# A change to a kernel

A Trainium2 kernel in raw Bass. Each change is traced through the code before it is run; then its result is given, and at the end why.

## The inputs

From the reference program:

~~~python
D_MODEL = 1024
BATCH = 1
SEQ = 512
DEPTH = 1
HEAD_DIM = 64
ATT_GROUPS = ((128, 1), (512, 4), (2048, 16))
HEADS_PER_GROUP = 4
N_ATT_HEADS = HEADS_PER_GROUP * len(ATT_GROUPS)
ATT_WIDTH = N_ATT_HEADS * HEAD_DIM
ATT_MERGED = HEADS_PER_GROUP * HEAD_DIM
BLK = 128
POOL_WINDOWS = (2, 4, 8, 16)
POOL_GROUP_WIDTH = 3 * D_MODEL // 16
POOL_WIDTH = POOL_GROUP_WIDTH * len(POOL_WINDOWS)
D_FF = 4 * D_MODEL
N_IN = 3 * ATT_WIDTH + POOL_WIDTH + 2 * D_MODEL
NORM_EPS = 1e-6
ALIBI_MAX_BIAS = 8.0
RET_W = 3 * D_MODEL // 8
RET_HEADS = RET_W // HEAD_DIM
HGRN_W = 3 * D_MODEL // 8
HGRN_HEADS = HGRN_W // HEAD_DIM
HGRN_DK = HEAD_DIM
GLA_W = D_MODEL // 4
GLA_HEADS = GLA_W // HEAD_DIM
GLA_DK = HEAD_DIM // 2
GLA_QK = GLA_HEADS * GLA_DK
GLA_GATE_RANK = 16
GLA_TAU = 16.0
D_MIX = RET_W + HGRN_W + GLA_W
CHUNK = 64
ROPE_BASE = 10000.0
EPS = 1e-6
F_MIN = 1e-30
N_GROUPS = 4
EXPERTS_PER_GROUP = 8
N_EXPERTS = N_GROUPS * EXPERTS_PER_GROUP
TOP_K_INNER = 2
N_MOD = 6
def setup_inputs(seed=0):
    out = dict(first_inputs(seed))
    for name, value in second_inputs(seed + 1).items():
        if name != "x":
            out[name + "_2"] = value
    return out
def setup_inputs(seed=0):
    import zlib
    import numpy as np
    out = dict(_drawn_inputs(seed))
    spreads = {}
    factors = {'norm_mix_g': 3.695,
     'norm_mlp_g': 2.948,
     'norm_mix_2': 6.343,
     'norm_ffn_2': 4.684,
     'ret_norm_2': 8.0,
     'hgrn_norm_2': 8.0,
     'gla_ba_2': 7.512,
     'gla_norm_2': 8.0,
     'router_group_b_2': 35.589,
     'router_expert_b_2': 22.605,
     'norm_final_2': 8.824}
    for name, (base, spread) in spreads.items():
        noise = np.random.default_rng([zlib.crc32(name.encode()), seed]).standard_normal(out[name].shape)
        drawn = base * np.exp(spread * noise) if base else spread * noise
        out[name] = jnp.asarray(drawn.astype(out[name].dtype))
    for name, factor in factors.items():
        out[name] = (out[name] * factor).astype(out[name].dtype)
    return out
~~~

## The kernel

This version passes the check below. Parts that the changes do not touch are left out, as marked.

~~~python
import numpy as np
import concourse.bass as bass
from concourse import mybir
from contextlib import ExitStack
F32 = mybir.dt.float32
F32R = mybir.dt.float32r
I32 = mybir.dt.int32
U32 = mybir.dt.uint32
ACT = mybir.ActivationFunctionType
ALU = mybir.AluOpType
AX = mybir.AxisListType
P = 128
S = 512
D = 1024
NC = S // P
# ... lines 16 to 19 left out
A0 = 0
# ... lines 21 to 33 left out
N_EXP = 32
N_GROUP, PER_GROUP = 4, 8
N_LOG = N_GROUP + N_EXP
BLOCK = 64
# ... lines 38 to 42 left out
OVER_AT = 16
# ... lines 44 to 49 left out
NEG = -1.0e30
# ... lines 51 to 57 left out
HALF = D // 2
KP = 6
def build(nc, t):
    ctx = ExitStack()
    with ctx:
# ... lines 63 to 79 left out
        EXP = sb("experts", [P, RING - 2, E_UNIT])
        X = sb("x", [P, NC, D])
        IDN = sb("ident", [P, P])
        COLS = sb("cols", [P, 72])
        SS = sb("sumsq", [P, 8])
# ... lines 85 to 89 left out
        PS = ctx.enter_context(nc.psum_tensor("ps", [P, 8, 512], F32))
        def ar(off, n, rows=P):
            return AR[0:rows, off:off + n]
# ... lines 93 to 134 left out
        EXPF = EXP[:, :, :].rearrange("p x n -> p (x n)")
        SCORES = [EXPF[:, 16384:18944], EXPF[:, 18944:21504], ar(8192, 2560)]
        MASK = EXPF[:, 21504:22528].bitcast(U32).rearrange("p (l s) -> p l s", l=8)
        OB = ar(19968, 512)
        DT = EXPF[:, 22528:24576].rearrange("p (b h s) -> p b h s", b=2, h=2)
        RET = [EXPF[:, 13824:16384], ar(17408, 2560)]
        GT = EXPF[:, 10752:12288].rearrange("p (a s) -> p a s", a=3)
        TOT = EXPF[:, 28672:30720].rearrange("p (a s) -> p a s", a=4)
        SQT = ar(20480, 512)
        RD = SS[:, 0:8]
# ... lines 145 to 147 left out
        IDXG, IDXS = ar(13080, 52).bitcast(U32), ar(13132, 52).bitcast(U32)
# ... lines 149 to 152 left out
        ROW_F = ar(13312, 1024)
# ... lines 154 to 158 left out
        H2 = EXPF[:, 16384:20480].rearrange("p (c n) -> p c n", c=NC)
        XTR = EXPF[:, 20480:22528].rearrange("p (b k n) -> p b k n", b=2, k=KD)
        JHOT, BHOT = ar(18432, 512).rearrange("p (x j) -> p x j", x=8), ar(18944, 512).rearrange("p (x a e) -> p x a e", x=8, a=2)
        ECMP = ar(18432, 20 * N_EXP, 1).rearrange("p (b e) -> p b e", b=20)
        NBC = ar(19072, 224).rearrange("p (e n) -> p e n", e=N_EXP)
# ... lines 164 to 175 left out
        OHS, POS = ar(20240, 160).rearrange("p (c e) -> p c e", e=N_EXP), ar(20400, 160).rearrange("p (c e) -> p c e", e=N_EXP)
# ... lines 177 to 184 left out
        XG = ar(14336, 1536).rearrange("p (b n) -> p b n", b=3)
        XT = ar(15872, 1024).rearrange("p (b n) -> p b n", b=2)
        YB = ar(16896, 1024).rearrange("p (b n) -> p b n", b=2)
        SGM, HR = ar(17920, 128), ar(18048, 128)
# ... lines 189 to 194 stand in the diff
        hi_ready, lo_ready, unit_done = sem("hi_ready"), sem("lo_ready"), sem("unit_done")
        const_in = sem("const_in")
        stored = sem("stored")
        dve_link, pool_link = sem("dve_link"), sem("pool_link")
# ... lines 199 to 212 left out
        norm_sq, norm_rs, norm_xn, norm_tr, norm_ft, norm_hi, norm_lo = [
            sem("norm_" + x) for x in ("sq", "rstd", "scaled", "transposed", "gained", "hi", "lo")]
        def squares(act, j, added, count):
            for c in range(NC):
# ... lines 217 to 220 left out
                act.activation(XN[:, c, :], X[:, c, :], ACT.Square, accum_out=SS[:, c:c + 1]).then_inc(norm_sq, 1)
        def norm_bank(j, k):
            return k if j < 2 else 4 + k % 4
        def norm_act(act, j, chunks, gain=None):
            if chunks:
                act.wait_ge(norm_rs, RS_MIX)
            for c in chunks:
                act.activation(XN[:, c, :], X[:, c, :], ACT.Copy, scale=SS[:, 4 + c:5 + c]).then_inc(norm_xn, 1)
            for k in range(KD):
                act.wait_ge(norm_tr, KD * j + k + 1)
                src = PS[:, norm_bank(j, k), :]
                if gain is not None:
                    act.activation(UH[:, k, :], src, ACT.Copy, scale=COLS[:, gain + k:gain + k + 1]).then_inc(norm_hi, 1)
                else:
                    act.activation(UH[:, k, :], src, ACT.Identity, scale=MODC[:, 8 + k:9 + k], bias=MODC[:, k:k + 1]).then_inc(norm_hi, 1)
        RS_MIX = 4 * NC + 2
        def norm_pool_chunk(pool, j, c):
            pool.wait_ge(norm_sq, NC * j + c + 1)
            pool.tensor_scalar(SS[:, c:c + 1], SS[:, c:c + 1], 1.0 / D, EPS, ALU.mult, ALU.add).then_inc(norm_rs, 1)
            pool.wait_ge(norm_rs, 2 * (NC * j + c) + 1)
            pool.tensor_tensor(SS[:, 4 + c:5 + c], SS[:, c:c + 1], COLS[:, 60:61], ALU.pow).then_inc(norm_rs, 1)
        def norm_pool(pool, j):
            pool.wait_ge(norm_sq, NC * j + NC)
            pool.tensor_scalar(SS[:, 0:4], SS[:, 0:4], 1.0 / D, EPS, ALU.mult, ALU.add).then_inc(norm_rs, 1)
            pool.wait_ge(norm_rs, RS_MIX - 1)
            pool.tensor_tensor(SS[:, 4:8], SS[:, 0:4], COLS[:, 60:64], ALU.pow).then_inc(norm_rs, 1)
        def norm_pe_chunks(pe, j):
            for c in range(NC):
                pe.wait_ge(norm_xn, NC * j + c + 1)
                for k in range(KD):
# ... lines 251 to 253 left out
                    for x in range(c + 1) if late else (c,):
                        last = pe.transpose(PS[:, k, x * P:(x + 1) * P], XN[:, x, k * P:(k + 1) * P], IDN[:, :])
                    if c == NC - 1:
                        last.then_inc(norm_tr, 1)
        def norm_pe(pe, j):
            pe.wait_ge(norm_xn, NC * j + NC)
            for k in range(KD):
# ... lines 261 to 263 left out
                for c in range(NC):
                    last = pe.transpose(PS[:, b, c * P:(c + 1) * P], XN[:, c, k * P:(k + 1) * P], IDN[:, :])
                last.then_inc(norm_tr, 1)
        def norm_scale(dve, j, chunks):
            for c in chunks:
                dve.wait_ge(norm_rs, 2 * (NC * j + c) + 2)
                dve.tensor_scalar(XN[:, c, :], X[:, c, :], SS[:, 4 + c:5 + c], None, ALU.mult).then_inc(norm_xn, 1)
        def norm_dve(dve, j, gain=None):
            for k in range(KD):
                dve.wait_ge(norm_hi, KD * j + k + 1)
                src, hi = PS[:, norm_bank(j, k), :], UH[:, k, :].bitcast(F32)
                if gain is not None:
                    dve.scalar_tensor_tensor(UL[:, k, :], src, COLS[:, gain + k:gain + k + 1], hi, ALU.mult, ALU.subtract).then_inc(norm_lo, 1)
# ... lines 277 to 309 left out
        def tokens(pe, slot, src, ks, bank, chunk, start, stop):
# ... lines 311 to 324 left out
        pooled, nfb_in, pool_hi, pool_lo = sem("pooled"), sem("final_gain_in"), sem("pool_hi"), sem("pool_lo")
# ... lines 326 to 350 left out
        moe_in, wr, logits = [sem(x) for x in ("moe_in", "router_weights", "logits")]
        xr_tr, xr_a, xr_d, h2_d = [sem(x) for x in ("router_x_transposed", "router_x_first", "router_x_last", "h2_scaled")]
        rt_arg, rt_exp = sem("route_arg"), sem("route_exp")
        route_mm, jb_d, route_d, idx_d = [sem("route_" + x) for x in ("mm", "onehots", "experts", "idx")]
        hd_out, xg_in = sem("h2_out"), [sem(f"x_in{x}") for x in range(3)]
        xt_tr, xt_cp, ht_tr, ht_cp = sem("x_transposed"), sem("x_copied"), sem("h_transposed"), sem("h_copied")
        m_sig, m_hid, y_cp = [sem("expert_" + x) for x in ("sig", "hid", "y")]
# ... lines 358 to 361 left out
        xg_zero = sem("x_zeroed")
        over_step, over_x, over_y, over_in = [sem("overflow_" + x) for x in ("steps", "x_in", "y_out", "weights_in")]
        y_out, chunk_in = [sem("y_out0"), sem("y_out1")], [sem(f"chunk_in{c}") for c in range(NC)]
        fin_x, fin_d = sem("final_x"), sem("final_done")
# ... lines 366 to 417 left out
        def _(sp):
            sp.dma_start(X[:, 0, :], t["x"][:, 0, :]).then_inc(chunk_in[0], 16)
            sp.dma_start(COLS[:, :], t["cols"]).then_inc(const_in, 16)
            sp.dma_start(X[:, 2, :], t["x"][:, 2, :]).then_inc(chunk_in[2], 16)
            sp.dma_start(IDN[:, :], t["ident"]).then_inc(const_in, 16)
# ... lines 423 to 425 left out
            sp.dma_start(BIAS, t["bias"]).then_inc(late_in, 16)
# ... lines 427 to 463 left out
            def expert_part(b, part, signal):
                w = slice(UNIT * part, UNIT * part + UNIT)
# ... lines 466 to 470 left out
            sp.dma_start(GMB, t["mod_row"][0, 0:D].partition_broadcast(P)).then_inc(gm_in, 16)
# ... lines 472 to 482 left out
            def expert_weights(b):
                slot, e = place(b) % RING, t["w_exp"][b, :, :]
                before = place(b) - RING
                if before == OVER_AT:
                    sp.wait_ge(over_step, STEPS * n + 10)
                    before = None
                elif before > OVER_AT:
# ... lines 490 to 492 left out
                for part in range(2):
                    w = slice(UNIT * part, UNIT * part + UNIT)
# ... lines 495 to 498 left out
            for r, cols in ((1, MODC[:, 0:8]), (2, MODC[:, 8:16])):
                sp.dma_start(cols, t["mod_row"][0, D * r:D * r + D].rearrange("(k p) -> p k", p=P), allow_slow_non_contiguous=True).then_inc(moe_in, 16)
            sp.dma_start(WR, t["w_router"]).then_inc(moe_in, 16)
            sp.dma_start(ROUTE, t["route_consts"]).then_inc(moe_in, 16)
            sp.dma_start(B_LOG, t["b_router"].partition_broadcast(P)).then_inc(moe_in, 16)
            sp.dma_start(IOTA, t["iota"]).then_inc(moe_in, 16)
            for h in range(2):
                sp.dma_start(GH[64 * h:64 * h + 64, :], t["mod_row"][0, 3 * D + HALF * h:3 * D + HALF * h + HALF].partition_broadcast(64)).then_inc(moe_in, 16)
            sp.dma_start(ROW_F, t["norm_final_2"].partition_broadcast(P)).then_inc(moe_in, 16)
# ... lines 508 to 530 left out
            for b in range(RING, OVER_AT):
                expert_weights(b)
            sp.wait_ge(route_d, 1)
            n = sp.value_load(NRI, min_val=1, max_val=OVER)
            with sp.Fori(0, n) as j:
                e = sp.value_load(EBI[0:1, bass.ds(j, 1)], min_val=0, max_val=N_EXP - 1)
                sp.wait_ge(over_step, STEPS * j + 10)
# ... lines 538 to 555 stand in the diff
            if n >= 2:
                act.wait_ge(att_o, n - 1)
            act.activation(PTB[:, n % 2, 0:nb, :], PS[:, 2:4, :].rearrange("p b (c n) -> p (b c) n", c=4)[:, 0:nb, :],
                           ACT.Copy).then_inc(att_p, 1)
        def pair_out(act, n):
# ... lines 561 to 570 left out
        def _(act):
            for c in (1, 3):
                act.dma_start(X[:, c, :], t["x"][:, c, :]).then_inc(chunk_in[c], 16)
            act.wait_ge(const_in, 16 * NCONST)
            squares(act, 0, None, 0)
# ... lines 576 to 586 stand in the diff
                split_hi(act, 0, n // 2, n % 2)
                act.wait_ge(unit_done, n + 1)
                j, b = n - B0, 2 * (n % 2)
                if j % 3 == 0:
                    act.activation(QK[:, 2 * j:2 * j + 2, :], PS[:, b:b + 2, :], ACT.Copy).then_inc(z_out, 1)
# ... lines 592 to 603 left out
            for a in range(KP):
                act.wait_ge(mix_mm, 1) if a < 3 else act.wait_ge(unit_done, E0)
                act.activation(VH[:, a, :], PS[:, a, :], ACT.Copy, scale=COLS[:, 8 + a:9 + a]).then_inc(mix_out, 1)
# ... lines 607 to 613 left out
            for n, (g, q, cs) in enumerate(steps):
                act.wait_ge(att_m, n + 1)
                for c in cs:
                    for hh in range(2):
                        col = st_col(g, q, hh)
                        e = scored(n, hh, c, 0 if c else 1, 2)
                        act.activation(e, e, ACT.Exp, bias=ST[:, c, col:col + 1], accum_out=ST[:, c, col + 4:col + 5]).then_inc(att_e, 1)
# ... lines 621 to 657 left out
            act.activation(CA[:, :], COLS[:, 24:32], ACT.Sigmoid).then_inc(c_act, 1)
# ... lines 659 to 678 left out
            for c in range(NC):
                act.wait_ge(mo_add, 29 + c)
                act.activation(XN[:, c, :], X[:, c, :], ACT.Square, accum_out=SS[:, c:c + 1]).then_inc(br_sq, 1)
            squares(act, 2, x2_d, 0)
            norm_act(act, 2, range(NC))
            for n in range(H0, I0):
                split_hi(act, 0, n // 2, n % 2)
                if n == H0 + 1:
# ... lines 687 to 689 left out
                    act.activation(SINS, TRG[:, 2, :], ACT.Sin, scale=COLS[:, 53:54]).then_inc(trig, 1)
                    act.activation(COS, TRG[:, 3, :], ACT.Sin).then_inc(trig, 1)
                if n % 2:
                    h = (n - H0) // 2
                    act.wait_ge(unit_done, n + 1)
                    for c in (0, 2):
                        act.activation(V2[:, c:c + 2, HALF * h:HALF * h + HALF], PS[:, 4 * h + c:4 * h + c + 2, :], ACT.Copy).then_inc(z2_out, 1)
# ... lines 697 to 708 left out
            for n in range(J0 + 3, J0 + 6):
# ... lines 710 to 718 left out
                act.activation(HK[:, j, :], PS[:, 2 * (n % 2) + 1, :], ACT.Sigmoid, scale=-1.0).then_inc(hsig, 1)
# ... lines 720 to 722 left out
            act.activation(GQ, PS[:, 0, :], ACT.Copy, scale=float(np.float32(32.0 ** -0.5))).then_inc(z2_out, 1)
# ... lines 724 to 731 left out
            act.activation(GT[:, 0, :], PS[:, 7, :], ACT.Identity, bias=COLS[:, 51:52]).then_inc(ga_f, 1)
# ... lines 733 to 735 left out
            act.activation(GT[:, 1, :], GT[:, 1, :], ACT.Exp, scale=-1.0).then_inc(ga_f, 1)
            act.wait_ge(ga_f, 3)
            act.activation(GT[:, 1, :], GT[:, 1, :], ACT.Ln, bias=1.0).then_inc(ga_f, 1)
            act.wait_ge(ga_f, 5)
            act.activation(GF, GT[:, 2, :], ACT.Exp, scale=1.0 / 16.0).then_inc(ga_f, 1)
            def evict(i):
# ... lines 742 to 745 left out
                act.activation(SQT, PS[:, 6, :], ACT.Square).then_inc(hn_sq, 1)
            def root(i):
                act.wait_ge(hn_mm, 2 * i + 1)
                act.activation(RD, PS[:, 7, 0:S:64], ACT.Sqrt, bias=COLS[:, 58:59]).then_inc(hn_rt, 1)
# ... lines 750 to 783 left out
            def x_first(c):
                act.wait_ge(xr_tr, c + 1)
# ... lines 786 to 788 left out
            def square(c):
                act.wait_ge(wo2_add, 5 + c)
                act.activation(H2[:, c, :], X[:, c, :], ACT.Square, scale=D ** -0.5, accum_out=SS[:, c:c + 1]).then_inc(norm_sq, 1)
            def h2_row(c):
                act.wait_ge(norm_rs, RS_MIX + 2 * c + 2)
                act.activation(H2[:, c, :], X[:, c, :], ACT.Copy, scale=SS[:, 4 + c:5 + c]).then_inc(h2_d, 1)
# ... lines 795 to 816 left out
            for b in range(OVER_AT):
                gate(b, b % 2)
            act.wait_ge(route_d, 1)
            n = act.value_load(NRI, min_val=1, max_val=OVER)
            with act.Fori(0, n) as j:
                act.wait_ge(over_step, STEPS * j + (STEPS + 4))
                act.activation(SGM, PS[:, 1, 0:P], ACT.Sigmoid).then_inc(over_step, 1)
# ... lines 824 to 831 stand in the diff
            dve.wait_ge(const_in, 16 * NCONST)
            norm_scale(dve, 0, range(NC))
            dve.wait_ge(hi_ready, 1)
            dve.tensor_tensor(WL[:, 0, :], RAW[:, 0, :], WH[:, 0, :].bitcast(F32), ALU.subtract).then_inc(lo_ready, 1)
            norm_dve(dve, 0, 0)
            for n in range(A0, B0):
# ... lines 838 to 841 left out
            for n in range(C0, D0):
                split_lo(dve, 0, n // 2, n % 2)
                if n == C0:
                    dve.wait_ge(pooled, 1)
                    for a, r0, r1, g in pieces:
# ... lines 847 to 852 stand in the diff
                dve.wait_ge(mix_out, a + 1)
                dve.scalar_tensor_tensor(VL[:, a, :], PS[:, a, :], COLS[:, 8 + a:9 + a], VH[:, a, :].bitcast(F32),
                                         ALU.mult, ALU.subtract).then_inc(mixed_lo, 1)
            dve.wait_ge(late_in, 16 * NLATE)
            link.inc(dve.memset(SBUFS[:, 0, 0:4:2, 0:P], NEG))
            link(dve.memset(ST, 0.0))
            for n, (g, q, cs) in enumerate(steps):
# ... lines 860 to 862 left out
                if g == 0:
# ... lines 864 to 869 left out
                    else:
                        for hh in range(2):
                            last = dve.scalar_tensor_tensor(sums[:, hh, :, :], PS[:, hh, :].rearrange("p (c k) -> p c k", c=2), 0.125,
                                                            tab[:, hh, :].unsqueeze(1).broadcast_to([P, 2, 256]), ALU.mult, ALU.add)
                            link.inc(last)
                        link.wait()
                else:
# ... lines 877 to 879 left out
                    for hh in range(2):
                        last = dve.scalar_tensor_tensor(sums[:, hh, :, :], PS[:, hh, :].rearrange("p (c k) -> p c k", c=4), 0.125,
                                                        tab[:, hh, :].unsqueeze(1).broadcast_to([P, NC, P]), ALU.mult, ALU.add)
# ... lines 883 to 885 left out
                dve.tensor_reduce(ST[:, cs[0]:cs[-1] + 1, col:col + 2].rearrange("p c h -> p h c"), sums, AX.X, ALU.max,
# ... lines 887 to 900 left out
            link(dve.tensor_reduce(TOP, minus_max.rearrange("p c g h -> p c h g"), AX.X, ALU.min))
            dve.tensor_tensor(WT, TOP.unsqueeze(2).broadcast_to(every), minus_max, ALU.subtract).then_inc(stat, 1)
            dve.wait_ge(stat, 6)
            link(dve.tensor_tensor(SUMW, WT, sums, ALU.mult))
            link(dve.tensor_reduce(NORM, SUMW.rearrange("p c g h -> p c h g"), AX.X, ALU.add))
            link(dve.reciprocal(NORM, NORM))
            dve.tensor_tensor(WT, WT, NORM.unsqueeze(2).broadcast_to(every), ALU.mult).then_inc(stat, 1)
# ... lines 908 to 926 left out
            def att_gate(j):
# ... lines 928 to 932 left out
                both = slice(2 * j, 2 * j + 2)
# ... lines 934 to 975 left out
            dve.tensor_tensor(CA[:, :], CA[:, :], COLS[:, 24:32], ALU.mult).then_inc(c_act, 1)
# ... lines 977 to 1014 left out
            for c in range(NC):
                dve.scalar_tensor_tensor(X[:, c, :], X[:, c, :], SS[:, 4 + c:5 + c], NFB, ALU.mult, ALU.mult).then_inc(x2_d, 1)
# ... lines 1017 to 1071 left out
            def head_root(i):
                dve.wait_ge(hn_rt, i + 1)
                dve.reciprocal(RD, RD).then_inc(hn_d, 1)
# ... lines 1075 to 1079 left out
            def retention(j):
# ... lines 1081 to 1085 left out
                dve.tensor_tensor(near, PS[:, 0:2, :].rearrange("p h (c s) -> p h c s", c=4), decay[:, :, 0:P].unsqueeze(2).broadcast_to([P, 2, 4, P]), ALU.mult).then_inc(ret_a, 1)
# ... lines 1087 to 1141 left out
            def gated_out(x):
# ... lines 1143 to 1149 left out
                dve.tensor_tensor(TMPK[:, x % 2, :], PS[:, x, :], GMB[:, HALF * h:HALF * h + HALF], ALU.mult).then_inc(wo2_t, 1)
# ... lines 1151 to 1154 left out
            def x_last(c):
                dve.wait_ge(xr_tr, c + 1)
# ... lines 1157 to 1159 left out
            def router_weights():
                A, B = MODC[:, 8:16], MODC[:, 0:8]
                dve.wait_ge(moe_in, 144)
# ... lines 1163 to 1165 left out
                dve.tensor_tensor(WRA, WR, A.unsqueeze(2).broadcast_to([P, KD, N_LOG]), ALU.mult).then_inc(wr, 1)
                link(dve.tensor_tensor(WRB, WR, B.unsqueeze(2).broadcast_to([P, KD, N_LOG]), ALU.mult))
                dve.tensor_reduce(BWR, WRB.rearrange("p k n -> p n k"), AX.X, ALU.add).then_inc(wr, 1)
            def choose(c0):
                cs = slice(c0, c0 + 2)
                for c in range(c0, c0 + 2):
                    dve.wait_ge(norm_rs, RS_MIX + 2 * c + 2)
# ... lines 1173 to 1182 left out
                dve.tensor_tensor(RS[:, 0:4, cs].rearrange("p g c -> p c g"), GPAD[:, cs, 0:4], GTOP[:, cs, 0:1].broadcast_to([P, 2, 4]), ALU.subtract).then_inc(rt_arg, 1)
# ... lines 1184 to 1200 left out
                dve.tensor_tensor(OHS[:, cs, :], chosen[:, cs, 0, :], chosen[:, cs, 1, :], ALU.add).then_inc(jb_d, 1)
# ... lines 1202 to 1225 left out
            dve.wait_ge(route_mm, 1)
            pos = PS[:, 1, 0:160].rearrange("p (c e) -> p c e", e=N_EXP)
            link(dve.tensor_tensor(SLX.rearrange("p (c k) e -> p c k e", k=2), OH.rearrange("p (c k) e -> p c k e", k=2),
                                   pos[:, 0:NC, :].unsqueeze(2).broadcast_to([P, NC, 2, N_EXP]), ALU.mult))
            link(dve.tensor_reduce(SLOT, SLX, AX.X, ALU.add))
            dve.tensor_tensor(JHOT, IOTA.unsqueeze(1).broadcast_to([P, 8, BLOCK]), SLOT.unsqueeze(2).broadcast_to([P, 8, BLOCK]), ALU.is_equal).then_inc(jb_d, 1)
            dve.wait_ge(rt_exp, 1)
            link(dve.tensor_reduce(RS[:, 13, :], RS[:, 4:8, :].rearrange("p g c -> p c g"), AX.X, ALU.add))
# ... lines 1234 to 1236 left out
            link(dve.reciprocal(WGT[:, :, 0], RS[:, 13, :]))
            link(dve.tensor_tensor(WGT[:, :, 1], WGT[:, :, 0], RS[:, 9, :], ALU.mult))
            weight = WGT.rearrange("p c k -> p (c k)").unsqueeze(2)
            dve.tensor_tensor(SLX, OH, weight.broadcast_to([P, 8, N_EXP]), ALU.mult).then_inc(jb_d, 1)
            dve.wait_ge(route_mm, 2)
            dve.tensor_scalar(IDXG[:, 0:N_EXP], PS[:, 0, 0:N_EXP], COLS[:, 54:55], None, ALU.add).then_inc(idx_d, 1)
            dve.tensor_scalar(IDXS[:, 0:N_EXP], PS[:, 0, N_EXP:2 * N_EXP], COLS[:, 54:55], None, ALU.add).then_inc(idx_d, 1)
            link.inc(dve.tensor_copy(POS, pos))
            dve.wait_ge(route_mm, 3)
            link(dve.tensor_copy(WS[:, 0:N_EXP], PS[:, 7, 0:N_EXP]))
            def over_counts():
                link(dve.tensor_tensor(NBC, POS[:, NC, :].unsqueeze(2).broadcast_to([P, N_EXP, 7]), T64[:, 1:8].unsqueeze(1).broadcast_to([P, N_EXP, 7]), ALU.is_gt))
                link.inc(dve.memset(ENDA[:, 0:32], 0.0))
                link.inc(dve.memset(ENDB[:, 0:32], 0.0))
                link(dve.tensor_reduce(NB, NBC, AX.X, ALU.add))
# ... lines 1252 to 1256 left out
            def over_experts():
                end = ENDB[:, 32:64]
                link(dve.tensor_tensor(ECMP, end[0:1, :].unsqueeze(1).broadcast_to([1, 20, N_EXP]), IOTA[0:1, 0:20].unsqueeze(2).broadcast_to([1, 20, N_EXP]), ALU.is_le))
                link(dve.tensor_reduce(EB, ECMP, AX.X, ALU.add))
                link(dve.tensor_scalar(EBI, EB, float(N_EXP - 1), None, ALU.min))
                dve.tensor_scalar(NRI, end[0:1, 31:32], 1.0, None, ALU.max).then_inc(route_d, 1)
                link(dve.tensor_tensor(ENDA[:, 32:64], end, NB, ALU.subtract))
            def over_slots():
                first_block = ENDA[:, 32:64]
                link(dve.tensor_tensor(SLX, OH, first_block.unsqueeze(1).broadcast_to([P, 8, N_EXP]), ALU.mult))
                link.inc(dve.tensor_reduce(STS, SLX, AX.X, ALU.add))
                link(dve.tensor_tensor(GE, SLOT.unsqueeze(2).broadcast_to([P, 8, 7]), T64[:, 1:8].unsqueeze(1).broadcast_to([P, 8, 7]), ALU.is_ge))
                link(dve.tensor_reduce(POSF, GE, AX.X, ALU.add))
                link.inc(dve.tensor_scalar(NONE, POSF, 0.5, -1000.0, ALU.is_lt, ALU.mult))
                link.inc(dve.scalar_tensor_tensor(BO, STS, -1.0, POSF, ALU.add, ALU.add))
                link.inc(dve.scalar_tensor_tensor(SJ, POSF, -float(BLOCK), SLOT, ALU.mult, ALU.add))
                link.wait()
                link(dve.tensor_tensor(BO, BO, NONE, ALU.add))
            def over_onehots():
                link.inc(dve.tensor_tensor(JHOT, IOTA.unsqueeze(1).broadcast_to([P, 8, BLOCK]), SJ.unsqueeze(2).broadcast_to([P, 8, BLOCK]), ALU.is_equal))
                link(dve.tensor_tensor(BONE, IOTA[:, 0:20].unsqueeze(1).broadcast_to([P, 8, 20]), BO.unsqueeze(2).broadcast_to([P, 8, 20]), ALU.is_equal))
                link.inc(dve.tensor_tensor(BHOTO[:, :, 0:2, :], BONE.unsqueeze(2).broadcast_to([P, 8, 2, 20]), TOKC.unsqueeze(3).broadcast_to([P, 8, 2, 20]), ALU.mult))
                dve.tensor_tensor(BHOTO[:, :, 2, :], BONE, weight.broadcast_to([P, 8, 20]), ALU.mult).then_inc(jb_d, 1)
            def over_indices():
                dve.wait_ge(route_mm, 4)
                dve.tensor_scalar(IDXG[:, 32:52], PS[:, 7, 64:84], COLS[:, 54:55], None, ALU.add).then_inc(idx_d, 1)
                dve.tensor_scalar(IDXS[:, 32:52], PS[:, 7, 84:104], COLS[:, 54:55], None, ALU.add).then_inc(idx_d, 1)
                link(dve.tensor_copy(WS[:, 32:52], PS[:, 7, 104:124]))
            spread = [MODC[:, 8 * i:8 * i + 8].rearrange("p (h c) -> p c h", h=2).unsqueeze(3).broadcast_to([P, 4, 2, BLOCK]) for i in range(2)]
# ... lines 1286 to 1298 left out
            def y_copy(b, y, weight):
                dve.scalar_tensor_tensor(YB[:, y, :], PS[:, 5 + y, :], weight, GH, ALU.mult, ALU.mult).then_inc(y_cp, 1)
            def y_static(b):
                dve.wait_ge(m_down, b + 1)
                if b >= 2:
                    dve.wait_ge(y_out[b % 2], 16 * (b // 2))
                y_copy(b, b % 2, WS[:, b:b + 1])
            def overflow():
# ... lines 1307 to 1309 left out
                with dve.Fori(0, n) as j:
# ... lines 1311 to 1314 left out
                    dve.tensor_copy(WSC, WS[:, bass.ds(j + N_EXP, 1)])
                    dve.wait_ge(over_step, STEPS * j + (STEPS + 5))
                    dve.tensor_tensor(SGM, SGM, PS[:, 1, 0:P], ALU.mult).then_inc(over_step, 1)
                    dve.wait_ge(over_step, STEPS * j + (STEPS + 6))
                    dve.tensor_tensor(HR, SGM, PS[:, 1, P:2 * P], ALU.mult).then_inc(over_step, 1)
                    dve.wait_ge(over_step, STEPS * j + (STEPS + 8))
                    dve.tensor_copy(HT[:, 0, :], PS[:, 4, 0:P]).then_inc(over_step, 1)
# ... lines 1322 to 1327 stand in the diff
                    overflow()
                hidden(b, b % 2)
                if b < N_EXP - 1:
                    x_copy(b + 1, (b + 1) % 2)
                if b:
                    y_static(b - 1)
# ... lines 1334 to 1336 left out
                elif b == 4:
                    over_experts()
                elif b == 5:
                    over_slots()
                elif b == 6:
# ... lines 1342 to 1361 stand in the diff
            pool.wait_ge(late_in, 16 * NLATE)
            pool.wait_ge(z_out, NU_A)
            def window(dst, cur, d):
                link.inc(pool.tensor_copy(dst[:, :, 0:d], cur[:, :, 0:d]))
                link.inc(pool.tensor_tensor(dst[:, :, d:S], cur[:, :, d:S], cur[:, :, 0:S - d], ALU.add))
# ... lines 1367 to 1413 left out
            pool.tensor_scalar(SS[:, 0:4], SS[:, 0:4], 1.0 / D, EPS, ALU.mult, ALU.add).then_inc(br_rs, 1)
            pool.wait_ge(br_rs, 1)
            pool.tensor_tensor(SS[:, 4:8], SS[:, 0:4], COLS[:, 60:64], ALU.pow).then_inc(br_rs, 1)
# ... lines 1417 to 1437 left out
            for lev in range(1, 8):
                n, at, was = 512 >> lev, 512 - (1024 >> lev), 512 - (2048 >> lev)
                for a in (slice(3, 4), slice(0, 3)):
                    if lev > 1:
                        x = TOT[:, a, was:was + 2 * n]
                    else:
                        x = HF if a.start == 0 else GF.unsqueeze(1)
# ... lines 1445 to 1463 left out
            pool.memset(XG, 0.0).then_inc(xg_zero, 1)
            for c in range(NC):
                pool.wait_ge(wo2_t, c + 1)
                xs = X[:, c, 0:HALF]
                pool.tensor_tensor(xs, xs, TMPK[:, c % 2, :], ALU.add).then_inc(wo2_add, 1)
            def rstd(x):
                pool.wait_ge(norm_sq, NC * 3 + x + 1)
                c = x % NC
                pool.tensor_scalar(SS[:, c:c + 1], SS[:, c:c + 1], EPS, None, ALU.add).then_inc(norm_rs, 1)
                pool.wait_ge(norm_rs, RS_MIX + 2 * x + 1)
                pool.tensor_tensor(SS[:, 4 + c:5 + c], SS[:, c:c + 1], COLS[:, 60:61], ALU.pow).then_inc(norm_rs, 1)
            for c in range(NC):
                rstd(c)
# ... lines 1477 to 1479 left out
            halves_of_y = t["y"].rearrange("t (h n) -> (t h) n", h=2)
            def gather(b, buf, index, signal):
                pool.indirect_dma_start(XG[:, buf, :], None, halves_of_h2, bass.IndirectOffsetOnAxis(ap=index, axis=0),
                                        bounds_check=2 * S - 1, oob_is_err=False).then_inc(signal, 16)
# ... lines 1484 to 1494 stand in the diff
                gather(0, OVER_AT % 3, IDXG[:, 32:33], over_x)
                pool.wait_ge(xt_tr, OVER_AT)
                gather(OVER_AT + 1, place(OVER_AT + 1) % 3, IDXG[:, OVER_AT + 1:OVER_AT + 2], xg_in[place(OVER_AT + 1) % 3])
                for b in range(OVER_AT - 4, OVER_AT - 1):
# ... lines 1499 to 1502 left out
                with pool.Fori(0, n) as j:
                    pool.wait_ge(over_step, STEPS * j + (STEPS + 1))
                    pool.tensor_tensor(ENDA[:, 0:8], ENDB[:, 0:8], ENDB[:, 0:8], ALU.add)
                    pool.tensor_copy(IDXC[:, 0:1], IDXG[:, bass.ds(j + (N_EXP + 1), 1)])
                    pool.drain()
                    gather(0, OVER_AT % 3, IDXC[:, 0:1], over_x)
                    pool.wait_ge(over_step, STEPS * j + (STEPS + 11))
                    pool.tensor_tensor(ENDA[:, 8:16], ENDB[:, 0:8], ENDB[:, 0:8], ALU.add)
                    pool.tensor_copy(IDXC[:, 1:2], IDXS[:, bass.ds(j + N_EXP, 1)])
# ... lines 1512 to 1515 left out
            for b in range(N_EXP):
                if b != OVER_AT + 1:
                    if b >= 3:
                        pool.wait_ge(xt_tr, b - 1 if b == OVER_AT else b - 2)
                    gather(b, place(b) % 3, IDXG[:, b:b + 1], xg_in[place(b) % 3])
                if b == OVER_AT:
# ... lines 1522 to 1531 stand in the diff
            norm_pe_chunks(pe, 0)
            for n in range(A0, V0):
                unit_is_in(pe, n)
                if n >= 2:
                    pe.wait_ge(z_out, n - 1)
                for m in range(2):
                    last = feature(pe, n % 2, m, P, 256, U, 2 * (n % 2) + m, norm=0 if n == A0 and m == 0 else None)
# ... lines 1539 to 1541 left out
            for c in range(NC):
                for k in range(KD):
                    tok = slice(P * c, P * c + P)
# ... lines 1545 to 1554 left out
            for n in range(C0, D0):
                unit_is_in(pe, n)
                for c in range(NC):
                    for k in range(4):
                        kk = 4 * (n - C0) + k
                        last = three(pe, PS[:, 4 + c, :], (UH[:, kk, c:S:4], UL[:, kk, c:S:4]), wpair(n % 2, 512 * k, 512), kk == 0, kk == KD - 1)
# ... lines 1561 to 1579 left out
            def transposes(n):
# ... lines 1581 to 1583 left out
                for x, (hh, c, b) in enumerate(blks(n)):
                    last = pe.transpose(PS[:, 2 + x // 4, P * (x % 4):P * (x % 4) + P], scored(n, hh, c, b, b + 1), IDN[:, :])
# ... lines 1586 to 1598 left out
            def attention_scores(n):
# ... lines 1600 to 1602 left out
                for c in cs:
                    for hh in range(2):
                        r = slice(64 * hh, 64 * hh + 64)
# ... lines 1606 to 1699 left out
            for r, src in enumerate((2 * D, 2 * D + HALF, 3 * D, 3 * D + HALF, 4 * D, 4 * D + HALF, 5 * D, 5 * D + HALF)):
                if r == 7:
                    pe.wait_ge(mrow_d, 1)
                pe.matmul(PS[0:1, 1 + r % 7, :], COLS[:, 59:60], ACC[:, src:src + HALF], start=True, stop=True).then_inc(mod_mm, 1)
# ... lines 1704 to 1918 left out
            def router_x(c):
# ... lines 1920 to 1925 left out
                last.then_inc(xr_tr, 1)
# ... lines 1927 to 1947 left out
            pe.wait_ge(jb_d, 2)
            pe.matmul(PS[:, 1, 0:160], TRI, OHS.rearrange("p c e -> p (c e)"), start=True, stop=False)
            for c in range(NC):
                last = pe.matmul(PS[:, 1, N_EXP * (c + 1):160].rearrange("p (c e) -> p c e", e=N_EXP), ONES,
                                 OHS[:, c, :].unsqueeze(1).broadcast_to([P, NC - c, N_EXP]), start=False, stop=c == NC - 1)
            last.then_inc(route_mm, 1)
            pe.wait_ge(jb_d, 3)
            for x in range(8):
                for g in range(2):
                    last = pe.matmul(PS[BLOCK * g:BLOCK * g + BLOCK, 0, 0:64], JHOT[:, x, :], BHOT[:, x, :, :], start=x == 0, stop=x == 7)
            last.then_inc(route_mm, 1)
            pe.wait_ge(jb_d, 4)
            for x in range(8):
                for g in range(2):
                    last = pe.matmul(PS[BLOCK * g:BLOCK * g + BLOCK, 7, 0:N_EXP], JHOT[:, x, :], SLX[:, x, :], start=x == 0, stop=x == 7)
            last.then_inc(route_mm, 1)
            def over_index():
                pe.wait_ge(jb_d, 5)
                for x in range(8):
                    for g in range(2):
                        last = pe.matmul(PS[BLOCK * g:BLOCK * g + BLOCK, 7, 64:124], JHOT[:, x, :], BHOTO[:, x, :, :], start=x == 0, stop=x == 7)
                last.then_inc(route_mm, 1)
            def x_tr(b, buf, x, landed, count):
                pe.wait_ge(landed, count)
                for c in range(4):
                    last = pe.transpose(PS[:, 2 + x, P * c:P * c + P], XG[:, buf, P * c:P * c + P], IDN[:, :])
                    if (b, c) == (OVER_AT - RING + 3, 0):
                        last.then_inc(over_step, STEPS)
                last.then_inc(xt_tr, 1)
            def gate_up(b, slot, x, bank, count):
                pe.wait_ge(xt_cp, 2 * b + 2)
                pe.wait_ge(gu_in[slot], count)
                for k in range(KD):
                    h, c = k // 4, k % 4
                    for g in range(2):
                        last = pe.matmul(PS[BLOCK * g:BLOCK * g + BLOCK, bank, 0:256], XT[:, x, P * c + BLOCK * h:P * c + BLOCK * h + BLOCK],
                                         SLOTS[slot][:, HALF * k + 256 * g:HALF * k + 256 * g + 256], start=k == 0, stop=k == KD - 1)
                last.then_inc(unit_done, 1)
            def h_tr(b, count):
                pe.wait_ge(m_hid, count)
                pe.transpose(PS[:, 4, 0:P], HR, IDN[:, :]).then_inc(ht_tr, 1)
            def down(b, slot, x, count):
                pe.wait_ge(ht_cp, b + 1)
                pe.wait_ge(dn_in[slot], count)
                if b >= 2:
                    pe.wait_ge(y_cp, b - 1)
                for k in range(2):
                    for g in range(2):
                        w = 2 * UNIT + D * k + HALF * g
                        last = pe.matmul(PS[BLOCK * g:BLOCK * g + BLOCK, 5 + x, :], HT[:, x, BLOCK * k:BLOCK * k + BLOCK],
                                         SLOTS[slot][:, w:w + HALF], start=k == 0, stop=k == 1)
# ... lines 1999 to 2005 left out
            def overflow():
                pe.wait_ge(route_d, 1)
                n = pe.value_load(NRI, min_val=1, max_val=OVER)
                pe.wait_ge(xt_cp, 2 * OVER_AT + 2)
                with pe.Fori(0, n) as j:
                    pe.wait_ge(over_x, 16 * j + 16)
                    for c in range(4):
                        last = pe.transpose(PS[:, 3, P * c:P * c + P], XG[:, OVER_AT % 3, P * c:P * c + P], IDN[:, :])
# ... lines 2014 to 2016 left out
                    for k in range(KD):
                        h, c = k // 4, k % 4
                        for g in range(2):
                            last = pe.matmul(PS[BLOCK * g:BLOCK * g + BLOCK, 1, 0:256], XT[:, 1, P * c + BLOCK * h:P * c + BLOCK * h + BLOCK],
                                             SLOTS[OVER_SLOT][:, HALF * k + 256 * g:HALF * k + 256 * g + 256], start=k == 0, stop=k == KD - 1)
                    last.then_inc(over_step, 1)
                    pe.wait_ge(over_step, STEPS * j + (STEPS + 7))
                    pe.transpose(PS[:, 4, 0:P], HR, IDN[:, :]).then_inc(over_step, 1)
                    pe.wait_ge(over_step, STEPS * j + (STEPS + 9))
                    for k in range(2):
                        for g in range(2):
                            w = 2 * UNIT + D * k + HALF * g
                            last = pe.matmul(PS[BLOCK * g:BLOCK * g + BLOCK, 5, :], HT[:, 0, BLOCK * k:BLOCK * k + BLOCK],
                                             SLOTS[OVER_SLOT][:, w:w + HALF], start=k == 0, stop=k == 1)
# ... lines 2031 to 2033 left out
            for b in range(N_EXP):
                if b == OVER_AT:
                    pe.wait_ge(y_cp, b - 1)
# ... lines 2037 to 2040 left out
                if b < N_EXP - 1:
                    x_static(b + 1)
                if b:
                    down_static(b - 1)
                h_tr(b, b + 1)
# ... lines 2046 to 2051 stand in the diff
ATT_HEADS = 12
RET_HEADS = 6
HEAD_DIM = 64
def _rows(w, n0, n, kp=P):
    return w[:, n0:n0 + n].reshape(w.shape[0] // kp, kp, n).transpose(1, 0, 2)
# ... lines 2057 to 2062 left out
def _square(w, units, h_cols=HALF):
    for h in range(2):
        for kh in range(2):
            units.append(_unit(_rows(w[HALF * kh:HALF * kh + HALF], HALF * h, HALF)))
def _weight_units(t):
# ... lines 2068 to 2074 left out
    for kh in range(2):
        u.append(_unit(_rows(w[HALF * kh:HALF * kh + HALF], 1792, HALF)))
# ... lines 2077 to 2088 left out
    u.append(_unit(_rows(t["w_att_out"][0], 0, D)))
    _square(t["w_out"][0], u)
    for g in range(4):
        for s in range(4):
            u.append(_unit(_rows(t["w_mlp_in"][0], D * g + 256 * s, 256)))
        _square(t["w_mlp_out"][0][D * g:D * g + D], u)
# ... lines 2095 to 2110 left out
def _expert_units(t):
    rows = []
    for e in range(N_EXP):
        gate, up = t["expert_w_gate_2"][0, e], t["expert_w_up_2"][0, e]
        gate_up = np.concatenate([gate[:, :P], up[:, :P], gate[:, P:], up[:, P:]], 1)
        rows.append(np.concatenate([_unit(_rows(gate_up[:HALF], 0, HALF)), _unit(_rows(gate_up[HALF:], 0, HALF)),
                                    _unit(_rows(t["expert_w_down_2"][0, e], 0, D))], 1))
    return np.stack(rows)
def _cols(t):
# ... lines 2120 to 2129 left out
    c[:, 52] = np.tile((f(10000.0) ** (-np.arange(0, 64, 2, dtype=f) / 64)).astype(f), 4)
    c[:, 54] = FAR + np.arange(P) // BLOCK
# ... lines 2132 to 2137 left out
def _constants():
    f = np.float32
    c = {"ident": np.eye(P, dtype=f)}
# ... lines 2141 to 2146 left out
    slopes = (2.0 ** (-8.0 * (np.arange(ATT_HEADS) + 1.0) / ATT_HEADS)).astype(f)
    bias = np.full((P, 2048), NEG, f)
    q = np.arange(P)[:, None]
    band = P + q - np.arange(2 * P)[None]
    own = q - np.arange(P)[None]
    for h in range(HEADS_GRP):
        bias[:, 256 * h:256 * h + 256] = np.where((band >= 0) & (band <= P), -(slopes[h] * band.astype(f)), f(NEG))
        far = (4 * own).astype(f)
        bias[:, 1024 + P * h:1024 + P * h + P] = np.where(own >= 0, -(slopes[4 + h] * far), f(NEG))
        bias[:, 1536 + P * h:1536 + P * h + P] = np.where((own >= 0) & (own % 4 == 0), -(slopes[8 + h] * far), f(NEG))
    c["bias"] = bias
# ... lines 2158 to 2164 left out
    decay = np.zeros((RET_HEADS, P, S), f)
    key, tok = np.arange(P)[:, None], np.arange(S)[None]
# ... lines 2167 to 2171 left out
    tok = np.arange(P)[None]
# ... lines 2173 to 2177 left out
    c["iota"] = np.tile(np.arange(BLOCK, dtype=f), (P, 1))
    route = np.zeros((P, 280), f)
    route[:, 0:P] = np.triu(np.ones((P, P)), 1)
    route[:, P:2 * P] = 1
    tok = np.arange(S).reshape(NC, P).T
    places = np.stack([np.stack([2 * tok, 2 * (tok + S * k)], -1) for k in range(2)], 2)
# ... lines 2184 to 2189 stand in the diff
    from concourse.bass_utils import run_bass_kernel_spmd
    t = {name: np.asarray(a) for name, a in inputs.items()}
    data = _constants()
    data["x"] = np.ascontiguousarray(t["x"][0].reshape(NC, P, D).transpose(1, 0, 2))
# ... lines 2194 to 2206 left out
    for name, a in data.items():
        arrays["in_" + name] = a
        aps[name] = nc.dram_tensor("in_" + name, list(a.shape), mybir.dt.from_np(a.dtype), kind="ExternalInput").ap()
    aps["mod_row"] = nc.dram_tensor("mod_row", [1, 4 * D], F32, kind="Internal").ap()
    aps["gates"] = nc.dram_tensor("gates", [2, P, 8, S], F32, kind="Internal").ap()
    aps["h2"] = nc.dram_tensor("h2", [S, D], F32, kind="Internal").ap()
    aps["y"] = nc.dram_tensor("y", [2 * S, D], F32, kind="Internal").ap()
    aps["out"] = nc.dram_tensor("out", [1, S, D], F32, kind="ExternalOutput").ap()
# ... lines 2215 to 2217 left out
~~~

## The check

Each version is built for the chip and then run in the instruction-level simulator with its race detector on. The run must end, and the outputs must be finite and agree with the reference within bounds. A version can fail by a data race, a semaphore race, a deadlock, NaN or inf, wrong values, a read of memory that it has not written, or a refusal by the build. The simulator fills memory that was never written with NaN and refuses most reads of bytes that still belong to an earlier tile. The race detector takes semaphore waits and drains, with what follows from them, as order. Queue order serves between TensorE's matmuls and transposes, except in the row-tile case below; on another engine it does not order a compute instruction's write after an earlier compute instruction's read, whatever the distance. It also counts as data races, when nothing orders them, two engines on one PSUM bank and 32-partition quadrant, reads included; two matmuls from different row tiles of one tiling mode into one bank and quadrant; and two Pool instructions in which different Q7 cores both read or both write the same 16 partitions, the cores being counted from each operand's start partition. A wait on an engine's compute instruction covers its earlier compute instructions. Most reads of SBUF or PSUM bytes last written under another tensor's name are refused, padding included.

## Change 1, to the kernel above

~~~diff
--- before.py
+++ after.py
@@ -189,6 +189,9 @@
         HT = ar(18176, 256).rearrange("p (b n) -> p b n", b=2)
         YC = ar(0, 8192).rearrange("p (c k n) -> p c k n", c=NC, k=2)
         YBO = ar(18432, 512)
+        SEL, SELF = [ar(20000, 512), ar(18944, 512)], ar(20512, 2)
+        ZERO = EXPF[:, 12288:13312]
+        SUM_BANK = (2, 0, 4, 6)
         YW = ar(8192, 4096).rearrange("p (c n) -> p c n", c=NC)
         TMPK = ar(18432, 1024).rearrange("p (b s) -> p b s", b=2)
         loaded = [sem("loaded0"), sem("loaded1")]
@@ -538,18 +541,20 @@
                 for part in range(3):
                     w = slice(UNIT * part, UNIT * part + UNIT)
                     sp.dma_start(SLOTS[OVER_SLOT][:, w], t["w_exp"][bass.ds(e, 1), :, w].rearrange("o p n -> p (o n)")).then_inc(over_in, 16)
+            sp.wait_ge(route_mm, 4)
+            sp.dma_start(SEL[1], t["tokens"]).then_inc(moe_in, 16)
             for b in range(OVER_AT, N_EXP):
                 expert_weights(b)
             sp.wait_ge(over_y, 16 * n + 16)
-            sp.wait_ge(y_out[0], 16 * (N_EXP // 2))
-            sp.wait_ge(y_out[1], 16 * (N_EXP // 2))
+            sp.wait_ge(y_out[0], 16 * (N_EXP // 2 - 1))
+            sp.wait_ge(y_out[1], 16 * (N_EXP // 2 - 1))
             for c in range(NC):
                 for k in range(2):
                     sp.dma_start(YC[:, c, k, :], t["y"][S * k + P * c:S * k + P * c + P, :]).then_inc(chunk_in[c], 16)
             for c in range(NC):
                 sp.wait_ge(fin_d, c + 1)
                 sp.dma_start(t["out"][0, P * c:P * c + P, :], X[:, c, :]).then_inc(stored, 16)
-            sp.wait_ge(stored, 16 * NC)
+            sp.wait_ge(stored, 32 * NC)
         def pt_copy(act, n):
             nb = len(blks(n))
             act.wait_ge(att_t, n + 1)
@@ -576,11 +581,17 @@
             act.wait_ge(loaded[0], 16)
             act.activation(WH[:, 0, :], RAW[:, 0, :], ACT.Copy).then_inc(hi_ready, 1)
             norm_act(act, 0, (), 0)
+            def clear_y(i):
+                if i == 0:
+                    act.wait_ge(xg_zero, 1)
+                act.dma_start(t["y"][2 * P * i:2 * P * i + 2 * P, :].rearrange("(p a) n -> p a n", a=2), ZERO.unsqueeze(1).broadcast_to([P, 2, D])).then_inc(stored, 16)
             for n in range(A0, V0):
                 split_hi(act, 0, n // 2, n % 2)
                 act.wait_ge(unit_done, n + 1)
                 act.activation(PZ[:, 2 * n:2 * n + 2, :], PS[:, 2 * (n % 2):2 * (n % 2) + 2, :], ACT.Copy).then_inc(z_out, 1)
+                clear_y(n - A0)
             split_hi(act, 0, V0 // 2, V0 % 2)
+            clear_y(3)
             act.wait_ge(unit_done, V0 + 1)
             act.activation(VT[:, :, 0:256], PS[:, 2:4, :].rearrange("p b (c n) -> p (b c) n", c=2), ACT.Copy).then_inc(z_out, 1)
             for n in range(B0, C0):
@@ -824,8 +835,10 @@
             for b in range(OVER_AT, N_EXP):
                 gate(b, b % 2)
             for c in range(NC):
-                act.wait_ge(fin_x, c + 1)
-                act.activation(YW[:, c, :], X[:, c, :], ACT.Square, scale=D ** -0.5, accum_out=SS[:, c:c + 1]).then_inc(norm_sq, 1)
+                act.wait_ge(xr_tr, NC + c + 1)
+                act.activation(YW[:, c, :].rearrange("p (h n) -> p h n", h=2), PS[:, SUM_BANK[c]:SUM_BANK[c] + 2, :], ACT.Square, scale=D ** -0.5, accum_out=SS[:, c:c + 1]).then_inc(norm_sq, 1)
+                act.wait_ge(norm_sq, NC * 4 + c + 1)
+                act.activation(SS[:, 4 + c:5 + c], SS[:, c:c + 1], ACT.Sqrt, bias=COLS[:, 58:59]).then_inc(norm_rs, 1)
         @block.vector
         def _(dve):
             link = Link(dve, dve_link)
@@ -847,6 +860,7 @@
                         dve.scalar_tensor_tensor(PZ[r0:r1, a, :], pool_sum(a, r0, r1, g), 1.0 / (2 << g), PZ[r0:r1, a, :],
                                                  ALU.mult, ALU.subtract).then_inc(pooled, 1)
                     dve.wait_ge(pool_hi, 1)
+                    dve.wait_ge(stored, 16 * NC)
                     dve.tensor_tensor(VL[:, 0:KP, :], PZ, VH[:, 0:KP, :].bitcast(F32), ALU.subtract).then_inc(pool_lo, 1)
             lo(dve, E0)
             for a in range(KP):
@@ -1322,6 +1336,11 @@
                     dve.wait_ge(over_step, STEPS * j + (STEPS + 10))
                     dve.wait_ge(over_y, 16 * j + 16)
                     dve.scalar_tensor_tensor(YBO, PS[:, 5, :], WSC, GH, ALU.mult, ALU.mult).then_inc(over_step, 1)
+            def selectors():
+                dve.wait_ge(moe_in, 160)
+                link(dve.tensor_copy(SELF, IDXG[:, N_EXP - 2:N_EXP]))
+                link(dve.tensor_scalar(SEL[0], SEL[1], SELF[:, 0:1], None, ALU.is_equal))
+                dve.tensor_scalar(SEL[1], SEL[1], SELF[:, 1:2], None, ALU.is_equal).then_inc(jb_d, 1)
             x_copy(0, 0)
             for b in range(N_EXP):
                 if b == OVER_AT:
@@ -1342,20 +1361,29 @@
                     over_onehots()
                 elif b == 9:
                     over_indices()
-            y_static(N_EXP - 1)
-            def finish(c):
-                dve.wait_ge(norm_rs, RS_MIX + 2 * NC + 2 * c + 2)
-                dve.scalar_tensor_tensor(X[:, c, :], X[:, c, :], SS[:, 4 + c:5 + c], ROW_F, ALU.mult, ALU.mult).then_inc(fin_d, 1)
-            for c in range(NC):
+                elif b == OVER_AT + 2:
+                    selectors()
+            def add_rows(c):
                 dve.wait_ge(chunk_in[c], 48)
                 link(dve.tensor_tensor(X[:, c, :], X[:, c, :], YC[:, c, 0, :], ALU.add))
                 dve.tensor_tensor(X[:, c, :], X[:, c, :], YC[:, c, 1, :], ALU.add).then_inc(fin_x, 1)
-                if c:
-                    finish(c - 1)
-            finish(NC - 1)
+            add_rows(0)
+            y_static(N_EXP - 1)
+            add_rows(1)
+            add_rows(2)
+            def finish(c):
+                dve.wait_ge(norm_rs, RS_MIX + 2 * NC + c + 1)
+                link(dve.reciprocal(SS[:, 4 + c:5 + c], SS[:, 4 + c:5 + c]))
+                dve.scalar_tensor_tensor(X[:, c, :].rearrange("p (h n) -> p h n", h=2), PS[:, SUM_BANK[c]:SUM_BANK[c] + 2, :], SS[:, 4 + c:5 + c],
+                                         ROW_F.rearrange("p (h n) -> p h n", h=2), ALU.mult, ALU.mult).then_inc(fin_d, 1)
+            finish(0)
+            add_rows(3)
+            for c in range(1, NC):
+                finish(c)
         @block.gpsimd
         def _(pool):
             link = Link(pool, pool_link)
+            pool.memset(ZERO, 0.0).then_inc(xg_zero, 1)
             pool.wait_ge(const_in, 16 * NCONST)
             for c in range(NC):
                 norm_pool_chunk(pool, 0, c)
@@ -1484,11 +1512,12 @@
             def scatter_rows(rows, index, signal):
                 pool.indirect_dma_start(halves_of_y, bass.IndirectOffsetOnAxis(ap=index, axis=0), rows, None,
                                         bounds_check=4 * S - 1, oob_is_err=False).then_inc(signal, 16)
-            pool.wait_ge(xg_zero, 1)
+            pool.wait_ge(xg_zero, 2)
             def store(b):
                 pool.wait_ge(y_cp, b + 1)
                 if b == 0:
                     pool.wait_ge(idx_d, 2)
+                    pool.wait_ge(stored, 16 * NC)
                 scatter_rows(YB[:, b % 2, :], IDXS[:, b:b + 1], y_out[b % 2])
             def overflow():
                 pool.wait_ge(idx_d, 4)
@@ -1522,10 +1551,8 @@
                     overflow()
                 elif 4 <= b and not OVER_AT < b < OVER_AT + 3:
                     store(b - 4)
-            for b in range(N_EXP - 4, N_EXP):
+            for b in range(N_EXP - 4, N_EXP - 2):
                 store(b)
-            for c in range(NC):
-                rstd(NC + c)
         @block.tensor
         def _(pe):
             pe.wait_ge(const_in, 16 * NCONST)
@@ -2046,6 +2073,29 @@
                 if b == 8:
                     over_index()
             down_static(N_EXP - 1)
+            def place_rows(c, x):
+                for h in range(2):
+                    r = slice(BLOCK * h, BLOCK * h + BLOCK)
+                    pe.matmul(PS[:, SUM_BANK[c] + h, :], SEL[x][r, P * c:P * c + P], YB[r, x, :], start=x == 0, stop=False)
+            def sum_rows(c):
+                pe.wait_ge(fin_x, c + 1)
+                for h in range(2):
+                    last = pe.matmul(PS[:, SUM_BANK[c] + h, :], IDN[:, :], X[:, c, HALF * h:HALF * h + HALF], start=False, stop=True)
+                last.then_inc(xr_tr, 1)
+            pe.wait_ge(jb_d, 6)
+            pe.wait_ge(y_cp, N_EXP - 1)
+            for c in range(3):
+                place_rows(c, 0)
+            pe.wait_ge(y_cp, N_EXP)
+            place_rows(0, 1)
+            place_rows(1, 1)
+            sum_rows(0)
+            place_rows(2, 1)
+            sum_rows(1)
+            place_rows(3, 0)
+            place_rows(3, 1)
+            sum_rows(2)
+            sum_rows(3)
 POOL_TAPS = 16
 MIX_BLOCKS = ((0, 1), (0, 1, 2), (1, 2))
 HEADS_GRP = 4
@@ -2184,6 +2234,7 @@
     route[:, 256:272] = places.reshape(P, 16) - FAR
     route[:, 272:280] = BLOCK * np.arange(8)
     c["route_consts"] = route
+    c["tokens"] = 2 * np.tile(np.arange(S, dtype=f), (P, 1)) + (np.arange(P) // BLOCK).astype(f)[:, None]
     return c
 def kernel(**inputs):
     import concourse.bacc as bacc
~~~

### Trace

1. The hunks, in order.
 - Views: SEL[0] = AR 20000..20511, SEL[1] = AR 18944..19455, SELF = AR 20512..20513, ZERO = EXPF 12288..13311, SUM_BANK = (2, 0, 4, 6).
 - SP: a `tokens` load into SEL[1] on `moe_in`; y_out waits of 15 scatters per parity; a final `stored` wait of 128.
 - Act: four `clear_y` DMAs into `y`, counted on `stored`; the final squares read PSUM, then take a Sqrt counted on `norm_rs`.
 - DVE: a `stored` wait before VL; `selectors()`; reordered `add_rows` and `finish`.
 - Pool: a ZERO memset; `xg_zero` wait of 2; `stored` wait in store(0); stores 30, 31 and the final rstd calls go.
 - PE: `place_rows` and `sum_rows` after the last down.
 - Host: the `tokens` constant.

2. Clearing y. `t["y"][2 * P * i:2 * P * i + 2 * P, :]` for i = 0..3 covers rows 0..1023, exactly [2*S, D]. Destination and source are both [128, 2, 1024]; a source may repeat through a step of 0. The loop `range(A0, V0)` fills PZ two blocks at a time and PZ has KP = 6, so V0 = 3 and the calls are i = 0, 1, 2, then 3. Four DMAs give `stored` = 64 = 16 * NC. The wait is for the full sum, so partial completions cannot meet it early; nothing else increments `stored` until `fin_d`.

3. ZERO's bytes. `pool.memset(ZERO, 0.0).then_inc(xg_zero, 1)` is Pool's first instruction, and Act waits 1 before the first DMA. The XG memset makes it 2 on the same engine, matching `pool.wait_ge(xg_zero, 2)`. Does a later tensor overwrite ZERO while the DMAs read? DVE's VL write is now behind `stored` 64. The definitions of VL, XN, UH and PZ are left out, so an overlap with another early buffer cannot be decided.

4. Clears against scatters. store(0) waits `stored` 64 before the first write of `y`, and the overflow scatter comes later on Pool. The clears are complete before any scatter, as the completion count of the Trainium skill's "DMA: Bandwidth & Descriptors" requires.

5. Scatter counts. Stores now cover b = 0..29: up to 27 in the loop, then 28 and 29. Each parity has 15, and SP waits 16*15 = 240 on both. y_static(30) waits y_out[0] >= 240 (block 28); y_static(31) waits y_out[1] >= 240 (block 29). Both are met. YB[:,0] keeps block 30 and YB[:,1] block 31.

6. Does the earlier YC load hit live weights? YC is AR 0..8191. EXP has 30720 columns, RING - 2 slots of 6144, so RING = 7 and two slots lie elsewhere, presumably in AR. With place(b) = b below 16 and b + 1 from there on (the +1 is what `before == OVER_AT` suggests), block 30 uses slot 31 % 7 = 3 and block 31 slot 32 % 7 = 4; blocks 27, 28, 29 use 0, 1, 2. Block 29's down is over once y_cp = 30, which store(29) waited for. The load is safe if the AR slots are any but 3 and 4. The SLOTS list is left out; ring ends (0, 1 or 5, 6) are safe.

7. Tokens load. `moe_in` had nine DMAs (2 + WR + ROUTE + B_LOG + IOTA + 2 + ROW_F) = 144; the tenth makes 160, the value `selectors` awaits. SP issues it after route_mm 4, so PE has finished JHOT and BHOTO. DVE's NBC (19072..19295) and ECMP (18432..19071) reads precede jb_d 5, hence route_mm 4. YBO ends at 18944, just below SEL[1]. ENDA, WS, OH and BHOTO positions are left out.
 SP issues it before weights 16 onward, and it needs nothing from DVE's b = 18, so no cycle forms.

8. SEL[0] overlaps OHS (20240..20399) and POS (20400..20559); SELF also lies in POS. OHS was read for route_mm 1. POS was last read in over_counts, followed by linked waits. Both are dead at b = 18. SELF copies IDXG[:, 30:32], U32 to F32, ordered by the earlier link waits. SEL[0] is computed before SEL[1] overwrites its input in place, with a link between. jb_d goes from 5 to 6.

9. Values. IDXG is 2*tok + p//64 where filled and at least FAR where empty. `tokens` is 2*t + p//64. The comparison therefore gives a one at t = tok on each half's partitions. Row group h of YB holds half h of D, since GH is loaded that way. `SEL[x][r, P*c:...]` times `YB[r, x, :]` into bank SUM_BANK[c] + h places half h. The skipped y rows are zero from the clear, so nothing is counted twice. Empty rows select nothing, and their YB is finite because XG was cleared.

10. Row tiles. h = 0 always goes to the even bank and h = 1 to the odd one, so two 64-row tiles never share a bank. The identity matmul uses 128 rows, another tiling mode. Operands both start at partition 64*h, which the TensorE page demands. N = 512 fits one bank. `start=x == 0` clears the bank once; x = 1 and the identity add. Each place(c, 0) precedes place(c, 1), which precedes sum_rows(c).

11. Bank hand-over. Banks 2, 3: x_copy reads are covered by xt_cp 64. Banks 0, 1: m_hid 32, behind which Act's sigmoid lies through m_sig. Bank 4: ht_cp 32. Bank 5: y_cp 31. Banks 6, 7: place_rows(3, 0) follows y_cp 32. While DVE reads bank 6 for block 31, PE writes only 2, 3, 0, 1, 4, 5. No conflict.

12. Final waits. xr_tr was 4 from router_x; sums make 5..8, Act waits NC + c + 1. norm_sq was 16 by the rstd waits; Act waits 17..20. norm_rs was RS_MIX + 8; Act adds one each and `finish` waits RS_MIX + 8 + c + 1. The counts agree. SS columns' old Pool and DVE readers finished before the PE chain. Is the bias epsilon? COLS 58 is the head norms' Sqrt bias; its value is left out, but that use fits 1e-6. Sqrt then reciprocal replaces pow(-0.5), linked before use. The Sqrt error is tens of ULP.

13. Cycle check. DVE: add 0, y 31, add 1, add 2, finish 0, add 3, finishes. finish(0) needs sum_rows(0), which needs fin_x 1 and y_cp 32, both earlier on DVE. sum_rows(3) needs fin_x 4; add_rows(3) needs, of the finishes, only finish(0), and chunk_in[3] at 48, whose loads SP issues before its first `fin_d` wait. No cycle. finish(c) overwrites X[:, c] after PE read it, through xr_tr, Act and norm_rs. One PSUM operand and ROW_F from SBUF is legal. Output stores bring `stored` to 64 + 64 = 128 = 32 * NC.

14. Weighing. Every printed count, bank and index closes. The riskiest access is the early YC load over ring slots, closed for blocks up to 29 by `sp.wait_ge(y_out[...], 16 * (N_EXP // 2 - 1))` and by slots 3 and 4 for the last two; then ZERO and SEL[1], whose neighbours are partly unprinted. A data race there is the main remaining danger. The forecast is a pass.

Verdict before the run: it passes the check (chance of passing: 77 in 100).

### Result

The version passed the check. It also gave the right result on a Trainium2 chip.

## Why change 1 passed

A near version failed with a data race:

~~~text
RaceCondition: Single-core race (core 0)
WRITE(v_low) without proper synchronization with prior op READ(experts) that updates stored to 64, but this WRITE only waited on stored >= 0. The prior op is SDMA packets on HWDGE queue of Activation (qActDynamicHW) engines 0,1,2,3,4,5,6,7,8,9,10,11,12,13,14,15 (#5 on engine 0).
Prior Instruction I-660 : ACT DMACopy out=[dt.float32@y_set+786432:[[1024, 256], [1, 1], [1, 1024]]] in=[dt.float32@experts_set+12288:[[30720, 128], [0, 2], [1, 1024]]] queue=qActDynamicHW mode=Copy oob_is_err=True cce_op=AluOpType.bypass single_packet=False ant_dge_precooked=False  update:S[stored]+=16
[cut]
~~~

From that version to this one:

~~~diff
--- before.py
+++ after.py
@@ -861,4 +861,5 @@
                                                  ALU.mult, ALU.subtract).then_inc(pooled, 1)
                     dve.wait_ge(pool_hi, 1)
+                    dve.wait_ge(stored, 16 * NC)
                     dve.tensor_tensor(VL[:, 0:KP, :], PZ, VH[:, 0:KP, :].bitcast(F32), ALU.subtract).then_inc(pool_lo, 1)
             lo(dve, E0)
~~~

The easiest place to break is the life of `ZERO`, EXPF columns 12288..13311. `clear_y` lets four Act-queue DMAs read it while the early phases still reuse the `experts` bytes under other names. The near version lacked only `dve.wait_ge(stored, 16 * NC)` before `dve.tensor_tensor(VL[:, 0:KP, :], PZ, ...)`. Its message names both sides: WRITE(v_low) against READ(experts) by I-660, whose source is `experts_set+12288` and whose target is `y_set+786432`. That is row 768 = 2 * 128 * 3, so the last clear, i = 3.

The message's pair shows that `v_low` shares bytes with `ZERO`; the line placing VL is not printed. The Act engine's later work does not prove its DMA finished. The deciding rule, in the message and in the Trainium skill's "DMA: Bandwidth & Descriptors", is that a DMA is done only when its full semaphore count has arrived. Four DMAs of 16 give 64 = 16 * NC. Output stores raise `stored` only after `fin_d`, far later, so the wait needs all four clears in full. The source's content is ordered separately by `act.wait_ge(xg_zero, 1)`.

The trace in hindsight. The forecast was right. Step 3 decided it: it asked what overwrites `ZERO` during the reads and named the VL write "now behind `stored` 64", with the count from step 2. Step 3 left the overlap open; the message confirms it for `v_low`, and the pass leaves no reported race with any other early buffer. Step 14 ranked the early YC load above it. Step 6 left open which ring slots lie outside `experts`, step 7 left several AR placements open, and step 12 guessed COLS 58; the pass settles these for this run. The row length 30720 in the message agrees with step 6's EXP size.

To carry over. When a change adds DMAs that read a scratch view of a reused buffer, find the next writer of those bytes under any name and check that it waits for the full completion count of all those DMAs.
